# A change to a kernel

A Trainium2 kernel in Tile. Each change is traced through the code before it is run; then its result is given, and at the end why.

## The inputs

From the reference program:

~~~python
D_MODEL = 1024
BATCH = 1
SEQ = 1024
DEPTH = 1
M_HEADS = 4
M_HEAD_DIM = 128
M_WIDTH = M_HEADS * M_HEAD_DIM
M_CHUNK = 128
CONV_WIDTH = 4
N_HEADS = 8
N_KV_GROUPS = 2
N_REP = N_HEADS // N_KV_GROUPS
N_HEAD_DIM = 64
N_WIDTH = N_HEADS * N_HEAD_DIM
N_KV_WIDTH = N_KV_GROUPS * N_HEAD_DIM
CMP_BLOCK = 32
CMP_STRIDE = 16
CMP_HIDDEN = 2 * N_HEAD_DIM
SEL_BLOCK = 64
SEL_TOPK = 16
WINDOW = 512
NSA_Q_BLOCK = 64
REL_BUCKETS = 32
REL_MAX_DIST = 1024
N_BRANCH = 2
BRANCH_WIDTH = 512
D_FF = -(-8 * D_MODEL // (3 * 256)) * 256
RMS_EPS = 1e-6
BIG = 1e9
IN_SIZES = (M_WIDTH, M_WIDTH, M_WIDTH, M_WIDTH, M_HEADS, M_HEADS,
            N_WIDTH, 6 * N_KV_WIDTH, 3 * N_HEADS, N_BRANCH * D_MODEL)
D_IN_TOTAL = sum(IN_SIZES)
kernel_name = 'hybrid_mlstm_nsa_block'
_drawn_inputs = setup_inputs
def setup_inputs(seed: int = 0) -> dict:
    key = jax.random.key(seed)
    ks = jax.random.split(key, 20)
    nrm = lambda k, shape, scale: jax.random.normal(k, shape, jnp.float32) * scale
    x = nrm(ks[0], (BATCH, SEQ, D_MODEL), 1.0)
    g_norm_mix = 1.0 + nrm(ks[1], (DEPTH, D_MODEL), 0.02)
    w_in = nrm(ks[2], (DEPTH, D_MODEL, D_IN_TOTAL), D_MODEL ** -0.5)
    b_in = nrm(ks[3], (DEPTH, D_IN_TOTAL), 0.02)
    b_fgate = jnp.linspace(3.0, 6.0, M_HEADS, dtype=jnp.float32)[None, :] + nrm(ks[4], (DEPTH, M_HEADS), 0.1)
    conv_qk = nrm(ks[5], (DEPTH, CONV_WIDTH, 2 * M_WIDTH), CONV_WIDTH ** -0.5)
    g_mlstm_head = 1.0 + nrm(ks[6], (DEPTH, M_WIDTH), 0.02)
    pe_cmp = nrm(ks[7], (DEPTH, 2, CMP_BLOCK, N_HEAD_DIM), 0.1)
    w_cmp1 = nrm(ks[8], (DEPTH, 2, CMP_BLOCK * N_HEAD_DIM, CMP_HIDDEN), (CMP_BLOCK * N_HEAD_DIM) ** -0.5)
    w_cmp2 = nrm(ks[9], (DEPTH, 2, CMP_HIDDEN, N_HEAD_DIM), CMP_HIDDEN ** -0.5)
    rel_bias = nrm(ks[10], (REL_BUCKETS, N_HEADS), 0.5)
    w_branch = nrm(ks[11], (DEPTH, N_BRANCH, BRANCH_WIDTH, D_MODEL), BRANCH_WIDTH ** -0.5)
    w_out = nrm(ks[12], (DEPTH, D_MODEL, D_MODEL), D_MODEL ** -0.5)
    g_norm_ffn = 1.0 + nrm(ks[13], (DEPTH, D_MODEL), 0.02)
    w_gate = nrm(ks[14], (DEPTH, D_MODEL, D_FF), D_MODEL ** -0.5)
    w_up = nrm(ks[15], (DEPTH, D_MODEL, D_FF), D_MODEL ** -0.5)
    w_down = nrm(ks[16], (DEPTH, D_FF, D_MODEL), D_FF ** -0.5)
    g_final = 1.0 + nrm(ks[17], (D_MODEL,), 0.02)
    return {'x': x, 'g_norm_mix': g_norm_mix, 'w_in': w_in, 'b_in': b_in, 'b_fgate': b_fgate,
            'conv_qk': conv_qk, 'g_mlstm_head': g_mlstm_head, 'pe_cmp': pe_cmp, 'w_cmp1': w_cmp1,
            'w_cmp2': w_cmp2, 'rel_bias': rel_bias, 'w_branch': w_branch, 'w_out': w_out,
            'g_norm_ffn': g_norm_ffn, 'w_gate': w_gate, 'w_up': w_up, 'w_down': w_down, 'g_final': g_final}
def setup_inputs(seed=0):
    import zlib
    import numpy as np
    out = dict(_drawn_inputs(seed))
    spreads = {}
    factors = {'g_norm_mix': 4.534,
     'g_mlstm_head': 21.504,
     'pe_cmp': 4.225,
     'g_norm_ffn': 3.835,
     'g_final': 8.282,
     'b_in': 3.006}
    for name, (base, spread) in spreads.items():
        noise = np.random.default_rng([zlib.crc32(name.encode()), seed]).standard_normal(out[name].shape)
        drawn = base * np.exp(spread * noise) if base else spread * noise
        out[name] = __import__('jax').numpy.asarray(drawn.astype(out[name].dtype))
    for name, factor in factors.items():
        out[name] = (out[name] * factor).astype(out[name].dtype)
    return out
~~~

## The kernel

This version passes the check below. Parts that the changes do not touch are left out, as marked.

~~~python
from contextlib import ExitStack
import concourse.bass as bass
import concourse.tile as tile
from concourse import mybir
from concourse._compat import with_exitstack
from concourse.masks import make_identity
F32 = mybir.dt.float32
F32R = mybir.dt.float32r
AF = mybir.ActivationFunctionType
ALU = mybir.AluOpType
PSUM = bass.MemoryType.PSUM
P = 128
T = 1024
NT = 8
# ... lines 15 to 18 left out
NH = 8
# ... lines 20 to 27 left out
RW = 1920
# ... lines 29 to 33 left out
NTH = 3
NMB, NMX, NMC = 4, 0, 10
FB_ = 400
NZ_ = 14
SB0_ = 0
# ... lines 39 to 44 stand in the diff
WB_ = 120
MA_ = (60, 60, 60, 60)
KB_ = 20
EXPLN = "natural_log_exp_and_others"
def cast32(ap):
    return ap.bitcast(F32)
class Buf:
    def __init__(self, ap=None, prior=(), make=None):
        self.make = make
        self.ap, self.prior, self.w, self.r, self.over = ap, list(prior), [], [], False
        self.bank = None
class Step:
    def __init__(self, alts, fn, deps, writes, lat, rank, after):
        self.alts, self.fn, self.deps, self.writes = dict(alts), fn, deps, writes
        self.lat, self.rank, self.after, self.end, self.eng = lat, rank, after, None, None
class Plan:
    HOP, GAP, LOOK = 190.0, 120.0, {"PE": 16, "SP": 200, "ACT": 200, "DVE": 200, "Pool": 200}
    def __init__(self, banks, **clock):
        self.clock = dict({"PE": 0.0, "ACT": 0.0, "DVE": 0.0, "Pool": 0.0, "SP": 0.0}, **clock)
# ... lines 64 to 67 left out
    def buf(self, keys=(), ap=None, prior=(), make=None):
        b = Buf(ap, prior, make)
        for k in keys:
            p = self.at.get(k)
            if p is not None and p not in b.prior:
                b.prior.append(p)
            self.at[k] = b
        return b
    def step(self, alts, fn, reads=(), writes=(), lat=0.0, after=0.0, fill=False):
        deps = {d for b in reads for d in b.w} | {d for b in writes for d in b.w + b.r}
        for b in writes:
            if not b.w:
                for p in b.prior:
                    p.over = True
                    deps |= set(p.w + p.r)
        if any(b.over for b in (*reads, *writes)):
            raise RuntimeError("a region is used after it was given away")
        st = Step(alts, fn, deps, writes, lat, self.n - self.boost, after)
# ... lines 86 to 93 left out
    def free_banks(self):
        out = []
        for k in self.banks:
            if k[1] is None:
                out.append((0.0, k))
                continue
# ... lines 100 to 103 left out
    def ready(self, st, eng, free, first):
        t = st.after
        need = sum(1 for b in st.writes if b.ap is None and b.make is None)
# ... lines 107 to 115 left out
    def run(self):
        free = self.free_banks()
        while any(self.todo.values()) or self.fill:
# ... lines 119 to 125 left out
            for e, q in self.todo.items():
                c = self.clock[e]
                for n, st in enumerate(q[:self.LOOK[e]]):
                    r = self.ready(st, e, free, n == 0)
                    if r is None:
                        continue
# ... lines 132 to 138 left out
            for b in st.writes:
                if b.ap is None and b.make is not None:
                    b.ap = b.make()
# ... lines 142 to 154 left out
def body(ctx, tc, a, out, stop=None, dbg=None):
# ... lines 156 to 171 left out
    att = att_stack.enter_context(tc.tile_pool(name="att", bufs=1, side="right"))
# ... lines 173 to 175 left out
    VHA = att.tile([P, NT, 4, P], F32R, name="VHA", tag="VHL")
# ... lines 177 to 180 left out
    d_rep = [tc.dram_tile([P, RW], F32, name=f"d_rep{h}") for h in range(NH)]
    d_row = tc.dram_tile([NH, RW], F32, name="d_row")
# ... lines 183 to 193 left out
    class Stream:
# ... lines 195 to 216 left out
        def split(self, upto, pool=False):
            while self.ns <= min(upto, len(self.jobs) - 1):
# ... lines 219 to 222 left out
                if scale:
                    nc.scalar.activation(v, v, AF.Copy, scale=scale)
# ... lines 225 to 229 left out
                nc.scalar.activation(hi, v, AF.Copy)
                if pool:
                    m = v.shape[1]
                    for z in range(0, m, 2):
                        zs = slice(z, min(m, z + 2))
# ... lines 235 to 246 left out
    def split_evict(hi, lo, src):
        nc.scalar.activation(hi, src, AF.Copy)
# ... lines 249 to 285 left out
    d_vh = tc.dram_tile([P, NT * 4 * P], F32, name="d_vh")
    d_u = [tc.dram_tile([2, P, 4, P], F32, name=f"d_u{j}") for j in range(4)]
    d_mx = {k: [tc.dram_tile([P, T], F32, name=f"d_m{k}{j}") for j in range(4)] for k in "qkvo"}
    with ExitStack() as sa:
        ap_ = sa.enter_context(tc.tile_pool(name="stA", bufs=1, reuse_waits="tile"))
# ... lines 291 to 301 left out
        RL, RT = (ap_.tile([P, NH], F32R, name=f"rel{n}") for n in range(2))
# ... lines 303 to 317 left out
        def place(nm):
# ... lines 319 to 328 left out
            if k == "v":
                if "V" not in region:
                    region["V"] = att.tile([P, 4096], F32, name="VW", tag="VHL")
# ... lines 332 to 337 left out
            return two(gtile(nm[:2])[:, 1024 * n:1024 * n + 1024])
        def gtile(g):
            if g not in region:
                region[g] = ap_.tile([P, 2304], F32, name="R" + g, tag=g)
            return region[g]
        pA = Plan(BANK, ACT=900.0, DVE=1000.0, PE=1000.0, Pool=700.0, SP=700.0)
        landed = []
        V = (("DVE", 700.0),)
        ANY = (("DVE", 700.0), ("Pool", 1800.0))
        ENG = {"DVE": nc.vector, "Pool": nc.gpsimd}
        def stp(eng, cost, fn, reads=(), writes=(), **kw):
            return pA.step(((eng, cost),), lambda e: fn(), reads, writes, **kw)
        def load(eng, kb, parts, reads, writes, cost=450.0, after=0.0):
            q = {"SP": nc.sync, "ACT": nc.scalar, "Pool": nc.gpsimd}[eng]
            def go(e):
                for d_, s_ in parts:
                    q.dma_start(d_() if callable(d_) else d_, s_() if callable(s_) else s_)
                n = len(landed)
                t = st.end + ((2300.0 if kb > 100 else 1500.0) if st.end < 30000.0 else 2200.0 if eng != "Pool" else 4500.0)
                if eng != "Pool" and n >= 8:
                    t = max(t, landed[n - 8][0])
                big = [x for x in landed if x[1]]
                if kb > 100:
                    t = max([t] + [x[0] for x in big[-1:]]) + (3.06 if st.end < 30000.0 else 3.0) * kb
                if eng != "Pool" or kb > 100:
                    landed.append((t, kb > 100))
                st.lat = t - st.end
            st = pA.step(((eng, cost),), go, reads, writes, after=after)
            return st
        K = lambda ap=None, keys=(), make=None, prior=(): pA.buf(keys, ap, prior, make)
# ... lines 368 to 378 left out
        def act(cost, out_, x, fn, reads, writes, **kw):
            return stp("ACT", cost, lambda: nc.scalar.activation(out_(), x(), fn, **kw), reads, writes)
# ... lines 381 to 387 left out
        b_BB, b_rows = [K(BB) for _ in range(3)], [K(rows) for _ in range(9)]
        b_st = [K(stage[:, :, z]) for z in (slice(0, 128), slice(128, 280), slice(280, 288))]
        b_p0h, b_p0l = [K(p0h), K(p0h)], [K(p0l), K(p0l)]
# ... lines 391 to 396 left out
        def piece(nm, z):
            return K(None, keys=[(nm, z)], make=lambda: place(nm)[:, z, :], prior=prior_of(nm, z))
        def slot(nm, make=None):
# ... lines 400 to 413 left out
        def idle(n, cost=850.0):
# ... lines 415 to 504 left out
        def p0(i):
            ps = K()
            cs = slice(P * i, P * i + P)
            u = ub[i]
            ph, pl_ = p0h, p0l
            if i == 0:
# ... lines 511 to 513 left out
                for h in range(2):
                    stp("PE", 600.0, lambda h=h: prods(UTH, ph, range(4 * h, 4 * h + 4), True, False), [u[h], b_p0h[h]], [ps])
                stp("PE", 1070.0, lambda: prods(UTL, ph, range(KT), False, False), u[2:4], [ps])
                for h in range(2):
                    stp("PE", 535.0, lambda h=h: prods(UTH, pl_, range(4 * h, 4 * h + 4), False, True), [b_p0l[h]], [ps])
            else:
# ... lines 520 to 522 left out
                stp("PE", 3210.0, go, u + b_p0h + b_p0l, [ps])
            vt = VT[:, i % 2, 0:256].rearrange("p (n d) -> p n d", n=4)
            vb, hb = K(vt, keys=[("vt", i % 2)]), K(VHA, keys=[("vh", i)])
# ... lines 526 to 528 left out
            stp("Pool", 300.0, lambda: nc.gpsimd.tensor_copy(GT[:, i, :], VT[:, i % 2, 256:288]), [vb], [b_GT])
            act(430.0, lambda: VHA[:, i, :, 0:64], lambda: vt, AF.Copy, [vb], [hb])
            ew((("Pool", 1100.0),), lambda: VHA[:, i, :, 64:128], lambda: vt, lambda: cast32(VHA)[:, i, :, 0:64], ALU.subtract, [vb], [hb])
# ... lines 532 to 538 left out
        def fsplit(q, j, src, reads):
            if q == 4:
                i = 2 * j + 1
                cs = slice(P * i, P * i + P)
                b = K(True, prior=[ub[i][0], ub[i][2]])
# ... lines 544 to 549 left out
            act(630.0, lambda: hi, src, AF.Copy, reads, [b])
            ew(ANY, lambda: lo, src, lambda: cast32(hi), ALU.subtract, reads, [b])
        def forms(j):
            p12, p22 = ptb[2 * j + 1]
            fsb[3, j] = ub[2 * j + 1][1::2]
            cs = slice(P * (2 * j + 1), P * (2 * j + 2))
            us = ub[2 * j + 1][0::2]
            load("SP", 512, [(d_u[j][z], cast32((UTH, UTL)[z])[:, 0:4, cs]) for z in range(2)], us, [dub[j]])
            c, t1, t2, t4 = (piece(nm, z) for nm in ("g00", "g01") for z in range(2))
            at = lambda b: (lambda: four(b.ap))
            c11, c21 = cpy[2 * j, 0], cpy[2 * j, 1]
            act(480.0, at(c), at(p12), AF.Copy, [p12], [c])
# ... lines 562 to 570 left out
        load("ACT", 4, [(grow, a["g_norm_mix"].rearrange("(o c) -> o c", o=1))], (), [b_g])
        load("ACT", 64, [(ident, a["cst"][:, 0:P])], (), [b_id])
        load("SP", 512, [(stage[:, :, 0:128], wk[:, :, C_VS:C_VS + P])], (), [b_st[0]], cost=1000.0)
        load("Pool", 32, [(stage[:, :, 280:288], wk[:, :, C_MI:C_MI + 8])], (), [b_st[2]], cost=700.0)
        load("Pool", 1, [(relt[64 * z:64 * z + 32, :], a["rel_bias"]) for z in range(2)], (), [b_relt], cost=1120.0)
        load("SP", 650, [(stage[:, :, 128:280], wk[:, :, C_VW:C_VW + 152])], (), [b_st[1]], cost=1000.0)
        load_x(1)
        load_x(2)
        for z, (d_, s_) in enumerate(((BB[:, 0:128], bin_[C_VS:C_VS + P]), (BB[:, 128:280], bin_[C_VW:C_VW + 152]), (BB[:, 280:288], bin_[C_MI:C_MI + 8]))):
            load("Pool", 70, [(d_, s_.partition_broadcast(P))], (), [b_BB[z]], cost=580.0, after=8500.0)
# ... lines 581 to 607 left out
        def merge_steps(t, names, over=None):
            rn, hn_, ln_ = names
            rb = slot(rn)
            load("SP", 512, [(lambda: rb.ap.rearrange("p a (k c) -> p (a k) c", c=P), wcols(win, C_MG + P * t))], (), [rb], cost=1000.0)
            if over:
                hb, lb = (slot(nm, make=mk) for nm, mk in zip((hn_, ln_), over))
# ... lines 614 to 616 left out
            act(1080.0, lambda: v8(hb), lambda: v8(rb), AF.Copy, [rb], [hb])
# ... lines 618 to 623 left out
            pA.step((("DVE", 1390.0), ("Pool", 3500.0)), low, [rb, hb], [lb])
            return hb, lb, v8
        def merge_part(t, part, mt, o, reads, fill=True, w=512):
            hb, lb, v8 = mt
            ps, ts_ = K(), slice(w * part, w * part + w)
# ... lines 629 to 632 left out
            load("SP", 256, [(d_mg[t][:, ts_], lambda: o.ap)], [o], [K(True)])
# ... lines 634 to 640 left out
        RB, SB_, OB, keep = {}, {}, {}, {}
        LO, HI = slice(0, P), slice(P, 2 * P)
        rows4 = lambda b: b.ap.rearrange("p a (k c) -> p (a k) c", k=2)
        def load_raw(m, khs=(0, 1)):
# ... lines 645 to 647 left out
            for kh in khs:
                b = RB[m, kh] = slot(RAWS[m].split()[kh])
                ks = slice(4 * kh, 4 * kh + 4)
# ... lines 651 to 655 left out
                load("SP", 512, parts, (), [b], cost=900.0)
        def sums(m, n):
# ... lines 658 to 668 left out
            elif n == 2:
                b = piece("x3", m % 2)
# ... lines 671 to 679 left out
        def prep(m, q):
# ... lines 681 to 688 left out
            b = OB[m, q] = slot(nm)
            pA.boost = PB_ if nop[0] <= 8 else 0
            act(630.0, lambda: four(b.ap[:, 0, :]), src, AF.Copy, [r], [b])
# ... lines 692 to 700 left out
        def out_piece(m, z=0):
            n = turn.setdefault(m, 0)
            if m >= NP - 2:
                return piece(("g00", "g01")[n // 2], n % 2)
            return piece(order4[n], z)
        def store(kb, parts, b, d):
            load("SP", kb, parts, [b] if isinstance(b, Buf) else b, [d])
        def finish(m, blk, ps, other):
# ... lines 709 to 732 left out
            else:
                total(760.0, v, x)
                if kind in "cv":
                    d_, db = (d_kc[col], dstc[col]) if kind == "c" else (d_mx["v"][j], dst["v", j])
                    store(256, [(par(d_, r), lambda: four(x.ap))], x, db)
                else:
                    y = out_piece(m, 1)
                    f = -0.125 if kind == "n" else 1.0
                    stp("ACT", 630.0, lambda: nc.scalar.activation(fr(y.ap), x.ap, AF.Copy, scale=f), [x], [y])
# ... lines 742 to 747 left out
                    for d_, t_ in zip(ds_, (y, x)):
                        store(256, [(par(d_, r), lambda t_=t_: four(t_.ap))], t_, db)
            turn[m] += 1
        def conv(m, col):
# ... lines 752 to 758 left out
            stp("ACT", 1080.0, lambda: nc.scalar.activation(flat(c.ap), flat(w.ap), AF.Copy, scale=tap(3)), [w, b_c], [c])
# ... lines 760 to 765 left out
        def product(m, q, part=None):
            o = OB[m, q]
            ps = pb.setdefault((m, q), K())
            js = slice(0, 4) if part is None else slice(2 * part, 2 * part + 2)
            cs = slice(P * js.start, P * js.stop)
# ... lines 771 to 780 left out
            if q == 1:
                c = v[1] = piece("x0", m % 2)
                act(520.0, lambda: c.ap, lambda: ps.ap, AF.Copy, [ps], [c])
            elif q == 2:
                finish(m, (0, 0), ps, v[1])
            elif q == 6:
                v[2] = piece("x1", m % 2)
                add(v[2], v[1])
            elif q == 7:
                v[3] = piece("x2", m % 2)
# ... lines 791 to 805 left out
        rv = lambda v, n: v.rearrange("(n c) -> n c", c=P)
        pA.boost = -300
        for z, (d_, s_) in enumerate(((rows[0:16, :], rv(bin_[0:2048], 16)), (rows[16:20, :], rv(bin_[C_NQ:C_NQ + 512], 4)),
                       (rows[20:26, :], rv(bin_[C_KV:C_KV + 768], 6)), (rows[26:42, :], rv(bin_[C_MG:C_MG + 2048], 16)),
                       (rows[R_CV:R_CV + 32, :], a["conv_qk"].rearrange("j (n c) -> (j n) c", c=P)),
# ... lines 811 to 817 stand in the diff
        stp("DVE", 300.0, lambda: nc.vector.tensor_copy(COLS, pm.ap[:, 0:N_ROW]), [pm], [b_c])
        pA.boost = -M0_
        mA = merge_steps(0, ("r0", "w0", "w2"))
        pA.boost = 0
        tile(1)
        for j in range(4):
# ... lines 824 to 831 left out
            merge_part(0, j, mA, K(RG0[:, 2048:2304], keys=[("mo", 0)], prior=b_st), lambda n, j=j: [x for i in (2 * j, 2 * j + 1) for x in (ub[i][0::2] if n >= 4 else ub[i][1::2])], fill=False, w=256)
# ... lines 833 to 843 left out
        def gates():
# ... lines 845 to 859 left out
            pA.todo["DVE"][-1].deps |= set(b_GT.w) | {b_rows[7].w[0]}
# ... lines 861 to 904 left out
            load("Pool", 16, [(d_M, M), (d_S, si)], gs, [b_MS], cost=1200.0)
            sd = d_S[:, P - 1:P]
            load("Pool", 16, [(DEC, bass.AP(tensor=sd.tensor, offset=sd.offset, ap=[[0, P], [P, 32]]))], [b_MS], [b_dec], cost=700.0)
            P_(lambda: nc.tensor.transpose(pq.ap[:, 0:32], g, ident[0:32, 0:32]), pq, gs)
            P_(lambda: nc.tensor.transpose(pq.ap[:, 32:64], em, ident[0:32, 0:32]), pq, gs)
            def cols():
# ... lines 911 to 916 stand in the diff
            parts = [(lambda r=r: oh.ap[r:r + 33, 0:RW], a["oh"]) for r in (0, 64)]
            stp("Pool", 2000.0, lambda: nc.gpsimd.memset(cast32(oh.ap)[32:64, 0:RW], 0.0), (), [oh])
            load("Pool", 500, parts, (), [oh], cost=1200.0)
            def halves():
                nc.vector.tensor_copy(RL[0:64], relt[0:64])
# ... lines 922 to 933 stand in the diff
            if not cmp_:
                v = cmp_["t"] = att.tile([P, 512], F32R, name="CMP", tag="cmp")
                cmp_["v"] = v[:, 0:256].rearrange("p (g c) -> p g c", g=2)
                cmp_["kh"], cmp_["kl"] = (v[:, z:z + 128].rearrange("p (g c) -> p g c", g=2) for z in (256, 384))
            return cmp_[nm]
        w2, hsv = MSC[:, 258:514].rearrange("p (j c) -> p j c", j=2), MSC[:, 722:848]
        b_w2, b_hs, b_cmp = K(w2, prior=small), K(hsv, prior=small + [sb_[i] for i in range(NT)]), K(True, prior=b_vt)
        def compress_0():
            load("SP", 64, [(w2[:, j, 64 * r:64 * r + 64], a["w_cmp2"][j]) for j in range(2) for r in range(2)], (), [b_w2], cost=1000.0)
            stp("DVE", 250.0, lambda: nc.vector.memset(cast32(cmp_view("t")), 0.0), (), [b_cmp])
        def compress(j):
            b6 = lambda n: (place("v0"), region["V"][:, 1024 * n:1024 * n + 2048])[1]
            kb = K(None, keys=[(nm, z) for nm in ("v0", "v1") for z in range(2)], make=lambda: b6(0), prior=prior_of("v0", 0))
# ... lines 947 to 952 left out
            load("SP", 1000, parts, [dstc[j]], [kb], cost=2000.0)
            ph = K()
            for z in range(4):
                wb, fb_ = piece("v2", z % 2), piece("v3", z % 2)
                wv = lambda wb=wb: wb.ap.rearrange("p (o c) -> p o c", c=P)
                fl = lambda fb_=fb_: fb_.ap[:, 0:8 * NCMP].rearrange("p (o g c) -> p o g c", o=4, g=2)
                load("SP", 256, [(wv, a["w_cmp1"][j].rearrange("(o p) c -> p o c", p=P)[:, 4 * z:4 * z + 4, :])], (), [wb], cost=600.0)
# ... lines 960 to 973 left out
                stp("PE", 220.0, lambda: nc.tensor.matmul(po.ap[:, 0:126], w2[:, 0, :], hsv, start=True, stop=True), [b_w2, b_hs], [po])
# ... lines 975 to 983 left out
            act(350.0, hi, p3, AF.Copy, [po], [b_cmp])
            ew((("DVE", 250.0),), lo, p3, lambda: cast32(hi()), ALU.subtract, [po], [b_cmp])
        ubr = []
        def restore():
            ubr.extend([x for i in range(NT) for n, x in enumerate(ub[i]) if not (i % 2 and n % 2 == 0)])
            for j in range(4):
                cs = slice(P * (2 * j + 1), P * (2 * j + 2))
                b = K(True, prior=fsb[4, j])
                load("Pool", 512, [((UTH, UTL)[z][:, 0:4, cs], d_u[j][z]) for z in range(2)], [dub[j]], [b], cost=1400.0)
# ... lines 993 to 995 left out
        def head_load(h, keys):
            for key in keys:
                n = "qkvMoS".index(key)
                b = HB[h, n] = slot(HS[h][n]) if HS[h][n] else HB[h, 2]
                if key in "MS":
                    r0 = (d_M if key == "M" else d_S)[8 * h:8 * h + 1, :]
                    src = bass.AP(tensor=r0.tensor, offset=r0.offset, ap=[[0, P], [1, T]])
                    load("SP", 512, [(lambda b=b: flat(b.ap), src)], [b_MS], [b], cost=600.0)
                else:
                    load("SP", 512, [(lambda b=b: flat(b.ap), d_mx[key][h])], [dst[key, h]], [b], cost=600.0)
        v8c = lambda b: b.ap.rearrange("p a (c t) -> p (a c) t", t=P)
        def values(h):
            MVb = HB[h, "MV"] = slot(f"x{2 * (h % 2)}")
            MV = XR[:, 2 * (h % 2)].rearrange("p (c t) -> p c t", t=MD + 1)
            stp("Pool", 250.0, lambda: nc.gpsimd.memset(MV[:, :, MD:MD + 1], 1.0), (), [MVb])
            for z in range(2):
# ... lines 1012 to 1016 left out
                stp("ACT", 560.0, lambda pv=pv, z=z: nc.scalar.activation(MV[:, 4 * z:4 * z + 4, 0:MD], four(pv.ap), AF.Copy), [pv], [MVb])
        def scale_q(h):
            SB, q = HB[h, 5], HB[h, 0]
            for z in range(4):
                zs = slice(2 * z, 2 * z + 2)
                stp("Pool", 900.0, lambda zs=zs: nc.gpsimd.tensor_tensor(v8c(SB)[:, zs], v8c(q)[:, zs], v8c(SB)[:, zs], ALU.mult), [q], [SB])
        def mask(h):
            MB = HB[h, 3]
            for z in range(4):
                zs = slice(2 * z, 2 * z + 2)
                stp("Pool", 900.0, lambda zs=zs: nc.gpsimd.tensor_tensor(v8c(MB)[:, zs], causal[:, None, :].to_broadcast([P, 2, P]), v8c(MB)[:, zs], ALU.subtract), b_rows[8:9], [MB])
        b_dvh = K(True)
        load("Pool", 2048, [(d_vh, cast32(VHA).rearrange("p i n c -> p (i n c)"))], b_vh, [b_dvh], cost=700.0)
# ... lines 1030 to 1033 left out
        for n, (m, q) in enumerate(seq):
# ... lines 1035 to 1040 left out
                    load_raw(m + 1)
                prep(m, q)
            if (m, q) == (NP - 2, 1):
                table("sigmoid_and_others")
                stp("ACT", 340.0, lambda: nc.scalar.activation(GT[:, :, 0:24], GT[:, :, 0:24], AF.Sigmoid), tabs[-1:], [b_GT])
# ... lines 1046 to 1052 stand in the diff
                compress_0()
                compress(0)
            if (m, q) == (5, 3):
                compress(1)
            if (m, q) == (8, 3):
# ... lines 1058 to 1063 left out
        SC = {}
        def ring(nm, aps, prior):
            SC[nm] = [aps, 0, prior]
        def take(nm):
            aps, n, prior = SC[nm]
            SC[nm][1] += 1
            k = (nm, n % len(aps))
            x = aps[n % len(aps)]
# ... lines 1072 to 1079 stand in the diff
        def core(h):
            q, k, v, MB, so, SB = (HB[h, n] for n in range(6))
            v8 = v8c
            xs = lambda n: XR[:, n].rearrange("p (c t) -> p c t", t=MD + 1)
            MVb, ndb = HB[h, "MV"], slot(f"x{2 * (h % 2) + 1}")
            MV, nd = xs(2 * (h % 2)), xs(2 * (h % 2) + 1)
            ss = take("ss")
            pas, PT, KW, CN = {}, {}, {}, take("CN")
            def st_a(c):
# ... lines 1089 to 1093 left out
                E_, PT[c], KW[c] = take("E"), take("PT"), take("KW")
                stp("ACT", 400.0, lambda: nc.scalar.activation(E_.ap, v8(MB)[:, c, :], AF.Exp, bias=GCOL[:, 8 * h + c:8 * h + c + 1]), [MB, b_gc, tabs[-1]], [E_])
                stp("DVE", 290.0, lambda: nc.vector.tensor_tensor(PT[c].ap, pa_.ap[:, 0:128], E_.ap, ALU.mult), [pa_, E_], [PT[c]])
                def kw(e):
                    if e == "DVE":
                        nc.vector.tensor_scalar(KW[c].ap, pa_.ap[:, 128:256], E_.ap[:, 127:128], None, ALU.mult)
                    else:
                        nc.scalar.activation(KW[c].ap, pa_.ap[:, 128:256], AF.Copy, scale=E_.ap[:, 127:128])
                pA.step((("DVE", 340.0), ("ACT", 340.0)), kw, [pa_, E_], [KW[c]])
            def st_b(c):
# ... lines 1104 to 1106 left out
                stp("PE", 225.0, lambda: nc.tensor.matmul(o(pn), PT[c].ap, v_, start=True, stop=c == 0), [PT[c], MVb], [pn])
                if c > 0:
                    stp("PE", 225.0, lambda: nc.tensor.matmul(o(pn), v8(SB)[:, c, :], CN.ap, start=False, stop=True), [SB, CN], [pn])
                if c < NT - 1:
                    pu = K()
                    stp("PE", 225.0, lambda: nc.tensor.matmul(o(pu), KW[c].ap, v_, start=True, stop=True), [KW[c], MVb], [pu])
# ... lines 1113 to 1116 left out
                stp("ACT", 290.0, lambda: nc.scalar.activation(nd[:, c, :], o(pn), AF.Copy), [pn], [ndb])
# ... lines 1118 to 1150 left out
            for half in range(2):
                hs = slice(4 * half, 4 * half + 4)
# ... lines 1153 to 1159 left out
            load("SP", 512, [(d_ym[h], lambda: flat(so.ap))], [so], [K(True)])
        def merge_B(t, names):
            mB = merge_steps(t, names)
            for z in range(2):
                merge_part(t, z, mB, piece("g00", z), lambda n: ubr if n == 4 else [])
# ... lines 1165 to 1190 left out
        nr = slot("r0", make=lambda: wpl.tile([P, T], F32, name="rawS", tag="raw", bufs=3).rearrange("p (n m) -> p n m", n=KT))
        load("SP", 512, [(lambda: nr.ap, wcols(win, C_MG + P * (NMB + 1)))], (), [nr], cost=1000.0)
# ... lines 1193 to 1196 left out
        VHL = att.tile([P, NT, 4, P], F32R, name="VHL", tag="VHL")
# ... lines 1198 to 1200 left out
    def fm_tile(n, psp, dtag, dbufs, evict, pool=False, deep=False, mark=False, steps=()):
        wh, wl = ws.get(n)
        for half in range(2):
            ps = psp.tile([P, 512], F32, name=f"d{n}_{half}", tag=dtag, bufs=dbufs)
            ts_ = slice(512 * half, 512 * half + 512)
# ... lines 1206 to 1220 left out
    def merge_tile(j, sp, psp, bufs, tag="mg", tbufs=1):
        def evict(ps, half):
            hs = slice(512 * half, 512 * half + 512)
# ... lines 1224 to 1233 left out
    def load_pair(p):
# ... lines 1235 to 1241 left out
        if p % 2 == 0:
            for j in (1, 0):
# ... lines 1244 to 1246 left out
                gs = slice(64 * g, 64 * g + 64)
                for t_, d_ in ((kh, d_kh), (kl, d_kl)):
                    for z in range(2):
                        nc.gpsimd.dma_start(t_[64 * z:64 * z + 64, :, 0:P], d_[j][gs, :].rearrange("p (b c) -> p b c", c=P))
# ... lines 1251 to 1254 left out
        for r in range(2):
            h = 2 * p + r
            f = kq.tile([P, T], F32, name=f"FB{h}", tag=f"FB{r}", bufs=1)
            w = kq.tile([P, 640], F32, name=f"FW{h}", tag=f"FW{r}", bufs=1)
            for t_, o_, n_ in ((f, 127, T), (w, FX + 127, 640)):
                d_ = d_rep[h][0:1, :]
                qf.dma_start(t_, bass.AP(tensor=d_.tensor, offset=d_.offset + o_, ap=[[RW - 1, P], [1, n_]]))
# ... lines 1262 to 1268 stand in the diff
        def c_dense():
            for j in range(NMB + NMX, NMB + NMX + NMC):
                yield from merge_tile(j, cp, psC, 1)
        order = (0, 7, 1, 6, 2, 5, 3, 4)
# ... lines 1273 to 1277 left out
        def s_job(u, kind, r):
            p, i = units[u]
            g = p // 2
            cs = slice(P * i, P * i + P)
# ... lines 1282 to 1316 left out
            def low():
                for e_, s_, f_, q, b in rows_:
                    nc.vector.tensor_tensor_reduce(e_, s_, f_, 1.0, 1.0e29, ALU.add, ALU.min, nx[:, q, b:b + 1])
            def exp():
                for e_, s_, f_, q, b in rows_:
                    nc.scalar.activation(e_, e_, AF.Exp, bias=nx[:, q, b:b + 1], scale=-1.0, accum_out=sm[:, q, b:b + 1])
            return low, exp
        def scale(u, part):
            p, i = units[u]
            sl = slice(0, 3, 2) if part == 0 else slice(1, 2)
            gt = GT[:, i, 6 * p:6 * p + 6].rearrange("p (r b) -> p r b", b=3)[:, :, sl]
            def first():
                rs, sm = RS[u][:, :, sl], SUM[u][:, :, sl]
                nc.vector.scalar_tensor_tensor(rs, sm, 1.0e-30, gt, ALU.max, ALU.mult)
                nc.vector.reciprocal(rs, rs)
            def one(b, r, eng="DVE"):
                n = (ncmp(i), P * (i + 1), P * nwin(i))[b]
                e = EX[u, "c"][:, r, 0:n] if b == 0 else EX[u, "w" if b == 2 else "s", r][:, 0:n]
                if eng == "ACT":
                    nc.scalar.activation(e, e, AF.Copy, scale=RS[u][:, r, b:b + 1])
# ... lines 1337 to 1352 left out
        def t_job(u, gi, grp, last):
# ... lines 1354 to 1364 left out
            def high():
                hl.append(cp.tile([P, 2, 2 * P], F32R, name=f"TH{u}_{gi}", tag="TH", bufs=NTH))
                nc.scalar.activation(hl[0][:, 0:m], pt[:, 0:m], AF.Copy)
# ... lines 1368 to 1370 left out
            def pv():
# ... lines 1372 to 1374 left out
                for z, (b, kb) in enumerate(grp):
                    if b == 0:
                        vv = VHC[:, g, :]
                    else:
                        vv = VHL[:, kb + (max(0, i - 4) if b == 2 else 0), 2 * (b - 1) + g, :]
# ... lines 1380 to 1382 left out
                if last:
                    os_ = cp.tile([P, 256], F32, name=f"os{u}", tag="os", bufs=2)
                    def out_copy():
                        nc.scalar.activation(os_, po, AF.Copy)
# ... lines 1387 to 1397 left out
        LAT, LATE = 180.0, 380.0
# ... lines 1399 to 1514 left out
        dstate = {"gate": 0.0}
# ... lines 1516 to 1518 left out
        def place_dense(t):
# ... lines 1520 to 1526 left out
            end = max(t, dstate["gate"]) + 3 * MM
# ... lines 1528 to 1532 left out
            gate = 0.0
            if kk == 7:
                clock["ACT"] = max(clock["ACT"], end + LAT) + 580.0
                gate = clock["ACT"] + LAT
                if half == 1:
                    gate = max(gate, split_end.get(tile_ + 1, 0.0) + LAT)
            dstate["gate"] = gate
# ... lines 1540 to 1542 left out
        while any(queues.values()):
            best = None
            for e in queues:
                cand = None
                for op in queues[e][:LOOK[e]]:
                    r = ready(op, e)
                    if r is None:
                        continue
                    st = max(r, clock[e])
                    if op.alt and op.alt[0] == e and clock["DVE"] < st:
                        continue
# ... lines 1554 to 1556 left out
                if e == "PE" and not dn["done"]:
                    dst = max(clock["PE"], dstate["gate"])
# ... lines 1559 to 1564 left out
            if op is None:
                place_dense(st)
                continue
# ... lines 1568 to 1619 left out
    with ExitStack() as se:
# ... lines 1621 to 1624 left out
        ring = [q1_tile(n, F32)[:, 2 * z:2 * z + 2, :].rearrange("p a c -> p (a c)") for n in (4, 0, 1) for z in range(2)]
        ys, sgs = {}, {}
        def load_y(*kk):
            for k in kk:
                ys[k] = []
                for src in [d_ym[k]] if k < 4 else [d_yn[0][k - 4], d_yn[1][k - 4]]:
                    ys[k].append(ring.pop(0))
                    ring.append(ys[k][-1])
                    nc.sync.dma_start(ys[k][-1], src[:, :])
        def split_y(k):
            y, *more = ys.pop(k)
            for y2 in more:
                nc.vector.tensor_tensor(y, y, y2, ALU.add)
            for half in range(2):
                hs = slice(512 * half, 512 * half + 512)
                split_evict(YH[:, k, hs], YL[:, k, hs], y[:, hs])
        def load_gates(d, half):
            hs = slice(512 * half, 512 * half + 512)
            sgs[d, half] = [gring.tile() for b in range(2)]
            for b in range(2):
                nc.sync.dma_start(sgs[d, half][b], d_mg[8 * b + d][:, hs])
# ... lines 1646 to 1652 stand in the diff
                    f()
                if (n, z) == (1, 9):
                    gring, late = early, gring
                    for half in range(2):
                        load_gates(0, half)
                    gring = late
        W = {}
        def branch(d, half, b):
            hs = slice(512 * half, 512 * half + 512)
# ... lines 1662 to 1669 left out
        def gate(d, half, b, ps, sg, hs, join=True):
            nc.vector.tensor_tensor(sg[b], ps, sg[b], ALU.mult)
            if b == 1 and join:
                blend(d, half)
        def blend(d, half):
            sg, hs = sgs.pop((d, half)), slice(512 * half, 512 * half + 512)
# ... lines 1676 to 1678 left out
        for half in range(2):
            load_gates(1, half)
        for d in range(2):
            W[d] = ws.get(j_br[d])
        ws.dma(j_br[2])
# ... lines 1684 to 1696 stand in the diff
            gate(d, half, b, *x)
            if n == 5:
                gring.n = 0
                gring, late = early, gring
                load_gates(2, 0)
                gring = late
        for d in range(2, 8):
            n = j_br[d]
            W[d] = ws.get(n)
            for half in range(2):
# ... lines 1707 to 1716 left out
                for b in range(2):
                    x = branch(d, half, b)
                    gate(d, half, b, *x, False)
                    if b == 0:
                        continue
# ... lines 1722 to 1744 left out
    ENG = {"DVE": nc.vector, "Pool": nc.gpsimd}
    ANY = (("DVE", 600.0), ("Pool", 1230.0))
# ... lines 1747 to 1750 left out
    def act(cost, out_, x, fn, reads, writes, **kw):
        return pl.step((("ACT", cost),), lambda e: nc.scalar.activation(out_(), x(), fn), reads, writes, **kw)
    def split_steps(hi, lo, src, reads, writes, lo_alts=V, hi_cost=520.0):
        act(hi_cost, hi, src, AF.Copy, reads, writes)
        ew(lo_alts, lo, src, lambda: cast32(hi()), ALU.subtract, reads + writes, writes)
    landed = []
    def dma(dst, src, reads=(), writes=(), kb=256, lat=2000.0, behind=None):
# ... lines 1758 to 1765 left out
        st = pl.step((("SP", 430.0),), go, reads, writes)
# ... lines 1767 to 1770 left out
    def slot_ap(n, dt):
        if n < 16:
            if n not in held or held[n].dtype != dt:
                held[n] = q2p.tile([P, 2, 512], dt, name=f"sl{n}_{len(held)}", tag=f"sl{n}", bufs=1)
# ... lines 1775 to 1785 left out
    def slot_buf(n, dt=F32):
        return pl.buf(keys_of(n), make=lambda: slot_ap(n, dt))
    def piece(c):
        n, z = divmod(c, 2)
        k = keys_of(n)
        h = len(k) // 2
        return pl.buf(k[h * z:h * z + h], make=lambda: slot_ap(n, F32)[:, z, :])
    def pieces(n):
        return [piece(2 * n + z) for z in range(2)]
# ... lines 1795 to 1798 left out
    QT = {5: 0, 7: 2, 6: 4}
# ... lines 1800 to 1807 left out
    for n in range(4):
# ... lines 1809 to 1811 left out
        act(950.0, lambda wh=wh: wh.ap, lambda rb=rb: rb.ap, AF.Copy, [rb], [wh])
# ... lines 1813 to 1815 left out
    dma(lambda: gFb.ap.rearrange("p a c -> p (a c)"), lambda: a["g_norm_ffn"].partition_broadcast(P), (), [gFb], kb=512)
    stb = [pl.buf((), sml) for _ in range(NT)]
    def wout(hf, i):
        ps = pl.buf()
        cs = slice(P * i, P * i + P)
# ... lines 1821 to 1837 left out
    LEFT, RIGHT = slice(0, 512), slice(512, 1024)
    h0, done = [], {}
    hdr = [pl.buf((), True) for _ in range(NT)]
    def left(i):
        b = piece(16 + i)
        h0.append(b)
        rows = slice(P * i, P * i + P)
# ... lines 1845 to 1851 left out
    def feats(i):
        pl.boost = 40
        b = fb[i] = slot_buf(12 + i % 3)
        half = lambda z: (lambda: b.ap[:, z, :])
        rows = slice(P * i, P * i + P)
# ... lines 1857 to 1863 left out
        for z in range(2):
            pl.step((("ACT", 520.0),), lambda e, z=z: nc.scalar.activation(
                half(z)(), h0[i].ap if z == 0 else half(1)(), AF.Copy, scale=sml[:, i, 4:5]), [stb[i], h0[i]], [b])
# ... lines 1867 to 1873 left out
    def fsplit(q, j, src, reads):
        if q in (5, 6, 7):
            keys = [("Q1", c, j) for c in range(4 * QT[q], 4 * QT[q] + 8)]
        else:
            kh, r = {1: (0, 0), 2: (1, 0), 3: (1, 1), 4: (0, 1)}[q]
            keys = [("UT", 2 * j + r, kh)]
        b = fsb[q, j] = pl.buf(keys, True)
        split_steps(lambda: blk(q)[0][:, :, j], lambda: blk(q)[1][:, :, j], src, reads, [b], V)
    def mixes(j):
# ... lines 1883 to 1888 left out
        c, t1, t2, t4 = (piece(x) for x in (16 + 2 * j, 17 + 2 * j, s0, s0 + 1))
        act(480.0, at(c), at(p12), AF.Copy, [p12], [c])
# ... lines 1891 to 1924 left out
    LO, HI = slice(0, P), slice(P, 2 * P)
    RB, SB_, OB = {}, {}, {}
# ... lines 1927 to 1939 left out
    def sums(m, n):
# ... lines 1941 to 1951 left out
        elif n == 2:
            b = piece(2 + m % 2)
# ... lines 1954 to 1962 left out
    def prep(m, q):
# ... lines 1964 to 1971 left out
        b = OB[m, q] = slot_buf(OSLOT[j % 6], F32R)
# ... lines 1973 to 1975 left out
    def finish(m, blk, ps, other):
        s_, w = divmod(m, 2)
        r, c = blk
        if w:
            t = piece(11 + ncount["u"] % 3)
            ncount["u"] += 1
        else:
            t = piece(20 + 2 * r + c)
        ew(V, lambda: t.ap, lambda: ps.ap, lambda: other.ap, ALU.add, [ps, other], [t])
        if w == 0:
            act(520.0, lambda: t.ap, lambda: t.ap, AF.Silu, (), [t])
            sil[s_, blk] = t
        else:
            g = sil[s_, blk]
            ew(PREP, lambda: t.ap, lambda: t.ap, lambda: g.ap, ALU.mult, [g], [t])
            dma(lambda: d_gu[2 * s_ + r][:, 512 * c:512 * c + 512], lambda: t.ap, [t], [gub[2 * s_ + r]])
    pb = {}
    def product(m, q, part=None):
        o = OB[m, q]
        ps = pb.setdefault((m, q), pl.buf())
        js = slice(0, 4) if part is None else slice(2 * part, 2 * part + 2)
        cs = slice(P * js.start, P * js.stop)
# ... lines 1998 to 2197 left out
def constants():
# ... lines 2199 to 2206 left out
    oh = np.zeros((33, RW), np.float32)
# ... lines 2208 to 2218 left out
def kernel(**inputs):
# ... lines 2220 to 2226 left out
    for k, v in data.items():
        arrays[f"in_{k}"] = v
        aps[k] = nc.dram_tensor(f"in_{k}", v.shape, mybir.dt.from_np(v.dtype), kind="ExternalInput").ap()
# ... lines 2230 to 2234 left out
~~~

## The check

Each version is built for the chip and then run in the instruction-level simulator with its race detector on. The run must end, and the outputs must be finite and agree with the reference within bounds. A version can fail by a data race, a semaphore race, a deadlock, NaN or inf, wrong values, a read of memory that it has not written, or a refusal by the build. The simulator fills memory that was never written with NaN and refuses most reads of bytes that still belong to an earlier tile. Tile gives a tile its slot at its first write; tiles of one tag take their slots in the order in which the code first writes them, while other ready work may be reordered; a deadlock over slots is found when the kernel is built.

## Change 1, to the kernel above

~~~diff
--- before.py
+++ after.py
@@ -39,6 +39,7 @@
 K0_ = 60
 NB_ = {1: 60, 2: 20}
 M0_ = 30
+RA_ = 13000.0
 PB_ = 100
 UB_ = 100
 CB_ = 120
@@ -811,7 +812,7 @@
                        (rows[R_GH:R_GH + 4, :], rv(a["g_mlstm_head"], 4)),
                        (rows[R_PE:R_PE + 32, :], a["pe_cmp"].rearrange("j (o w) d -> (j o) (w d)", w=2)),
                        (BF, a["b_fgate"].partition_broadcast(P)), (causal, a["cst"][:, P:2 * P]))):
-            load("Pool", 16, [(d_, s_)], (), [b_rows[z]], cost=560.0, after=22000.0)
+            load("Pool", 16, [(d_, s_)], (), [b_rows[z]], cost=560.0, after=RA_)
         pA.boost = 0
         pm, b_c = K(), K(COLS)
         stp("PE", 120.0, lambda: nc.tensor.transpose(pm.ap[:, 0:N_ROW], rows, ident[0:N_ROW, 0:N_ROW]), b_rows + [b_id], [pm], after=28000.0)
@@ -911,6 +912,7 @@
                 nc.vector.tensor_copy(GCOL, pq.ap[:, 0:32])
                 nc.vector.tensor_scalar(ECOL, pq.ap[:, 32:64], float(MD ** 0.5), None, ALU.mult)
             stp("DVE", 350.0, cols, [pq], [b_gc])
+        b_tail, b_drow = {}, K(True)
         def bias_rows():
             oh = K(None, keys=[(f"v{n}", z) for n in range(4) for z in range(2)], make=lambda: att.tile([P, 4096], F32R, name="VO", tag="VHL"), prior=b_vh)
             b_rl = K(RL)
@@ -922,12 +924,13 @@
                 nc.vector.tensor_copy(RT, relt)
                 nc.vector.tensor_tensor(RL[64:128], relt[64:128], cast32(RT)[64:128], ALU.subtract)
             stp("DVE", 400.0, halves, [b_relt], [b_rl])
-            for z in range(4):
-                sl = slice(RW // 4 * z, RW // 4 * z + RW // 4)
-                pb_, rr = K(), piece("x3", z % 2)
-                stp("PE", 220.0, lambda pb_=pb_, sl=sl: nc.tensor.matmul(pb_.ap[0:NH, 0:RW // 4], RL[0:97], oh.ap[0:97, sl], start=True, stop=True), [b_rl, oh], [pb_])
-                act(620.0, lambda rr=rr: rr.ap[0:NH, 0:RW // 4], lambda pb_=pb_: pb_.ap[0:NH, 0:RW // 4], AF.Copy, [pb_], [rr])
-                load("Pool", 15, [(d_row[:, sl], lambda rr=rr: rr.ap[0:NH, 0:RW // 4])], [rr], [K(True)], cost=560.0)
+            for z in range(8):
+                sl, r = slice(RW // 8 * z, RW // 8 * z + RW // 8), 1 + z % 2
+                pb_, rr = K(), K(None, keys=[("tail", r)], make=lambda r=r: gtile(f"g{r}")[0:NH, 2048:2048 + RW // 8], prior=(b_p0h, b_p0l)[r - 1])
+                b_tail[r] = [rr]
+                stp("PE", 110.0, lambda pb_=pb_, sl=sl: nc.tensor.matmul(pb_.ap[0:NH, 0:RW // 8], RL[0:97], oh.ap[0:97, sl], start=True, stop=True), [b_rl, oh], [pb_, rr])
+                act(350.0, lambda rr=rr: rr.ap, lambda pb_=pb_: pb_.ap[0:NH, 0:RW // 8], AF.Copy, [pb_], [rr])
+                load("SP", 15, [(d_row[:, sl], lambda rr=rr: rr.ap)], [rr], [b_drow], cost=450.0)
         small = b_BB + b_rows[:7] + [b_relt]
         cmp_ = {}
         def cmp_view(nm):
@@ -1046,7 +1049,7 @@
                 stp("DVE", 1360.0, lambda: nc.vector.reciprocal(GT[:, :, 0:24], GT[:, :, 0:24]), (), [b_GT])
             product(m, q)
             if q == 3 and 1 < m < NP - 2:
-                load("SP", 983, [(d_rep[m - 2], d_row[m - 2, :].partition_broadcast(P))], [OB[m, q]], [K(True)], cost=700.0)
+                load("SP", 983, [(d_rep[m - 2], d_row[m - 2, :].partition_broadcast(P))], [OB[m, q], b_drow], [K(True)], cost=700.0)
             if (m, q) == (NP - 1, 4):
                 restore()
             if (m, q) == (3, 3):
@@ -1072,8 +1075,8 @@
             return K(None if callable(x) else x, keys=[k], make=x if callable(x) else None, prior=prior if k not in pA.at else ())
         tail = lambda r, z: (lambda: gtile(f"g{r}")[:, 2048 + P * z:2048 + P * z + P])
         ring("E", [tail(0, 0), tail(0, 1)], b_st)
-        ring("PT", [tail(1, 0), tail(1, 1)], b_p0h)
-        ring("KW", [tail(2, 0), tail(2, 1)], b_p0l)
+        ring("PT", [tail(1, 0), tail(1, 1)], b_p0h + b_tail[1])
+        ring("KW", [tail(2, 0), tail(2, 1)], b_p0l + b_tail[2])
         ring("CN", [MSC[:, 129 * z:129 * z + 129] for z in range(2)], small)
         ring("ss", [MSC[:, 514 + 32 * z:546 + 32 * z].rearrange("p (a c) -> p a c", a=4) for z in range(2)], small)
         ring("jk", [MSC[:, 594 + 64 * z:658 + 64 * z].bitcast(mybir.dt.bfloat16) for z in range(2)], small + [sb_[i] for i in range(NT)])
@@ -1262,7 +1265,8 @@
             FB[h], FW[h] = f, w
     load_pair(0)
     behind(0)
-    nc.gpsimd.dma_start(VHL.rearrange("p i n c -> p (i n c)"), d_vh[:, :])
+    for z in (slice(0, 512), slice(512, 4096)):
+        nc.gpsimd.dma_start(VHL.rearrange("p i n c -> p (i n c)")[:, z], d_vh[:, z])
     with ExitStack() as sc:
         cp = sc.enter_context(tc.tile_pool(name="stC", bufs=1, reuse_waits="tile"))
         psC = sc.enter_context(tc.tile_pool(name="psC", bufs=1, space=PSUM, reuse_waits="tile"))
@@ -1646,7 +1650,7 @@
         early = Pieces([q1_tile(3, F32)[:, z, :] for z in range(4)])
         plan_y = {(0, 0): [lambda: load_y(0, 1, 2, 3)], (0, 2): [lambda: load_y(4)], (0, 8): [lambda: split_y(0)],
                   (0, 10): [lambda: split_y(1), lambda: load_y(5)], (0, 13): [lambda: split_y(2)], (1, 1): [lambda: split_y(3), lambda: load_y(6)],
-                  (1, 7): [lambda: split_y(4), lambda: load_y(7)], (1, 12): [lambda: split_y(5)]}
+                  (1, 7): [lambda: split_y(4), lambda: load_y(7)], (1, 12): [lambda: split_y(5)], (1, 14): [lambda: split_y(6)]}
         for n, j in enumerate(range(NMB + NMX + NMC, 16)):
             for z, _ in enumerate(merge_tile(j, gring, psD, 8)):
                 for f in plan_y.get((n, z), ()):
@@ -1684,13 +1688,7 @@
         for n, (d, half, b) in enumerate(FIRST):
             x = branch(d, half, b)
             if n == 0:
-                gate(d, half, b, *x)
-                split_y(6)
-                continue
-            if n == 1:
-                gate(d, half, b, *x)
                 split_y(7)
-                continue
             if n == 6:
                 ws.split(j_br[2])
                 ws.dma(j_br[3])
~~~

### Trace

1. The hunks, in order.
- `RA_ = 13000.0`: a new planner constant.
- The nine Pool loads into `rows`, `BF`, `causal` get `after=RA_` in place of 22000; buffers `b_rows[0..8]`.
- `b_tail` and `b_drow = K(True)` are created.
- `bias_rows`: 8 trips of 240 columns replace 4 of 480; staging moves from the `x3` pieces to `gtile("g1")`/`gtile("g2")[0:8, 2048:2288]`; the store to `d_row` moves from Pool to SP and writes `b_drow`.
- The `d_rep` load also reads `b_drow`.
- Rings `PT` and `KW` get `b_tail[1]`, `b_tail[2]` as extra priors.
- The `VHL` reload from `d_vh` becomes two DMAs.
- `plan_y` gains `(1, 14): split_y(6)`.
- In the `FIRST` loop, `split_y(7)` moves to `n == 0`, before the gate; two `continue` branches go.

2. `RA_`. `after` enters only through `t = st.after` in `ready`, so it moves the point at which the planner emits the loads. The transpose still lists `b_rows + [b_id]` as reads and keeps `after=28000.0`. Could the earlier DMAs land on bytes of `rows` still in other use? `b_rows` are `K(rows)` with no prior, so the plan never held them behind an earlier user at either time. The definition of `rows` is left out. The reader is ordered by the `reads` list in `deps`.

3. Indices of the new loop. `RW // 8` = 240. Trip z=0: `sl` = 0:240, r=1. z=1: 240:480, r=2. z=4: 960:1200, r=1. z=7: 1680:1920, r=2. The eight slices cover `RW` = 1920 exactly. The tile is `[P, 2304]` and the staging view ends at column 2288, inside it. `rr.ap` is `[8, 240]`, the shape of `pb_.ap[0:NH, 0:240]` and of `d_row[:, sl]`. The matmul writes 240 fp32 columns, within one bank of 512, with `start=True, stop=True`, so it overwrites. No new tile is added: `gtile` returns `region[g]` or creates the same tile the rings would.

4. Legality of the new operands. The activation reads PSUM and writes an F32 SBUF view starting at partition 0. The Trainium skill, "DMA: Bandwidth & Descriptors", ties a casting DMA to GpSimd; the moved store goes from the F32 tile `"R" + g` to the F32 `d_row`, so no cast is involved and `nc.sync` may issue it. Each row is a contiguous run of 960 bytes.

5. Does the staging area overwrite `p0h`/`p0l` while `p0` still reads them? The passing rings give `b_p0h` as prior of `tail(1, z)` and `b_p0l` as prior of `tail(2, z)`, which cover columns 2048:2304. The new buffer uses `prior=(b_p0h, b_p0l)[r - 1]`, the same pairing: r=1 takes `b_p0h`, r=2 takes `b_p0l`. The PE step lists `[pb_, rr]` as writes, so at the first write of `rr` the lines `p.over = True; deps |= set(p.w + p.r)` make it wait for every declared writer and reader of `p0h`/`p0l`. Does marking them over raise `"a region is used after it was given away"`? Only if a `p0(i)` step is declared after `bias_rows()`. The call site is left out. Its buffer `oh` takes `prior=b_vh`, the `hb` buffers that `p0` writes, and its memset already marks those over, so every `p0` is likely declared earlier.

6. The `b_dvh` load reads `b_vh`, so `bias_rows()` is called after that line, later than the last `p0`. The `ring` lines read `b_tail[1]` and `b_tail[2]`; they stand after the `seq` loop, whose `d_rep` load needs `d_row` from `m = 2`. Both keys are therefore filled before the rings are built.

7. Reuse of the two staging areas. Trip 2 takes key `("tail", 1)`, and `buf` appends trip 0's buffer to `prior`. Its matmul step then depends on trip 0's activation and on trip 0's store, which is in `p.r`. Emission follows `deps`, so the order written is store(0), matmul(2), activation(2), and Tile draws the write-after-read edge from the DMA read of `Rg1` to the activation. The last trips are z=6 (r=1) and z=7 (r=2), and `b_tail[r]` holds exactly those. `take` applies `prior` whenever `k not in pA.at`, which holds for both `("PT", 0)` and `("PT", 1)`; both overlap 2048:2288, and both wait for store(6). `KW` waits likewise for store(7).

8. A PE step with two writes. `need` counts only buffers with `b.ap is None and b.make is None`, which is `pb_` alone. `rr.ap` is made by `b.ap = b.make()` at that step, before the activation's lambda reads it. The bank assignment lines of `run` are left out. If `gtile` first creates `Rg1` here, its slot is given at the first write, by the activation; whether an older tile of tag `g1` or `g2` exists depends on the definitions of `p0h` and `place`, which are left out.

9. `b_drow`. All eight stores write it, so each depends on the one before and the `d_rep` load depends on all eight. Completion on the SP queue is not in issue order, so the read of `d_row[m - 2, :]` needs a wait: the stores are emitted first, and `d_row` is a `tc.dram_tile` whose read-after-write Tile tracks. The removed `x3` pieces drop out of that key chain; later `piece("x3", ...)` users link to their previous owner through `self.at`.

10. The `VHL` reload. Columns 0:512 are `i = 0`, columns 512:4096 are `i = 1..7`; `NT * 4 * P` = 4096 matches `d_vh`. The slices are disjoint, both stay on `nc.gpsimd`, which the F32 to F32R destination needs, and readers in `pv` are tracked against the tile.

11. `split_y(6)`. `load_y(6)` runs at (1, 1), so `ys[6]` exists. The ring has 6 pieces, s0..s5: k=0..3 take s0..s3, k=4 takes s4, s5, k=5 at (0, 10) takes s0, s1 after `split_y(0)`, `split_y(1)`; k=6 takes s2, s3 after `split_y(3)`; k=7 at (1, 7) takes s4, s5 after `split_y(4)`. No load order changes. The range is `range(14, 16)`, so n is 0 or 1. Does z reach 14? The yields of `merge_tile` are left out; the largest key in the passing plan is 13. Fourteen yields would skip the split and leave `YH[:, 6]` unwritten; `KT` = 8 steps per half over two halves, as `kk == 7` with `half == 1` in `place_dense` suggests, gives z up to 15.

12. The `FIRST` loop. At n=0, `branch` is emitted, then `split_y(7)`, then the common `gate`. In the passing code n=0 ran before splits 6 and 7 and n=1 before split 7, so neither reads those rows; later branches now follow both splits. The `continue` skipped the common `gate`, which those two branches had already called, and the tests for n=6 and n=5; `gate` still runs once per trip.

13. Weighing. No printed line shows a fault. The riskiest new access is the activation's write to `gtile(...)[0:NH, 2048:2288]`, closed by `prior=(b_p0h, b_p0l)[r - 1]` and by `b_p0h + b_tail[1]`, `b_p0l + b_tail[2]`. The residual risks are the unseen yield count behind `(1, 14)` and slot order under the shifted plan. The version is expected to pass.

Verdict before the run: it passes the check (chance of passing: 77 in 100).

### Result

The version passed the check.

## Why change 1 passed

A near version produced NaN or inf:

~~~text
NonfiniteError: d_row_92 has 122880 nan elements, 50%
~~~

From that version to this one:

~~~diff
--- before.py
+++ after.py
@@ -913,5 +913,5 @@
                 nc.vector.tensor_scalar(ECOL, pq.ap[:, 32:64], float(MD ** 0.5), None, ALU.mult)
             stp("DVE", 350.0, cols, [pq], [b_gc])
-        b_tail = {}
+        b_tail, b_drow = {}, K(True)
         def bias_rows():
             oh = K(None, keys=[(f"v{n}", z) for n in range(4) for z in range(2)], make=lambda: att.tile([P, 4096], F32R, name="VO", tag="VHL"), prior=b_vh)
@@ -931,5 +931,5 @@
                 stp("PE", 110.0, lambda pb_=pb_, sl=sl: nc.tensor.matmul(pb_.ap[0:NH, 0:RW // 8], RL[0:97], oh.ap[0:97, sl], start=True, stop=True), [b_rl, oh], [pb_, rr])
                 act(350.0, lambda rr=rr: rr.ap, lambda pb_=pb_: pb_.ap[0:NH, 0:RW // 8], AF.Copy, [pb_], [rr])
-                load("SP", 15, [(d_row[:, sl], lambda rr=rr: rr.ap)], [rr], [K(True)], cost=450.0)
+                load("SP", 15, [(d_row[:, sl], lambda rr=rr: rr.ap)], [rr], [b_drow], cost=450.0)
         small = b_BB + b_rows[:7] + [b_relt]
         cmp_ = {}
@@ -1050,5 +1050,5 @@
             product(m, q)
             if q == 3 and 1 < m < NP - 2:
-                load("SP", 983, [(d_rep[m - 2], d_row[m - 2, :].partition_broadcast(P))], [OB[m, q]], [K(True)], cost=700.0)
+                load("SP", 983, [(d_rep[m - 2], d_row[m - 2, :].partition_broadcast(P))], [OB[m, q], b_drow], [K(True)], cost=700.0)
             if (m, q) == (NP - 1, 4):
                 restore()
~~~

The weak point is the load `d_rep[m - 2] <- d_row[m - 2, :].partition_broadcast(P)`. The deciding rule comes from the code: `Plan` emits a step once its `deps` are met, and `step` builds `deps` from declared buffers. Tile orders a read behind writes traced before it, not behind writes traced later.

In the near version each of the eight stores wrote a fresh `K(True)`, and the load read only `OB[m, q]`. The planner could emit the load among the stores. The message fits: the broadcast view has 128 × 1920 = 245760 elements, and 122880 is 128 × 960, four slices of 240 columns. Likely four of the eight stores were not yet traced; the message names `d_row_92`, not the instruction.

This version gives every store `[b_drow]` as write and the load `[OB[m, q], b_drow]` as reads. So `{d for b in reads for d in b.w}` holds the load behind the stores, and Tile adds the completion wait.

The kernel before the change also had no such edge. It was likely protected in part by staging in `piece("x3", z % 2)`: `sums(m, 2)` takes one of the two keys, `("x3", m % 2)`, and so waited for the stores on that key, ahead of `OB[m, 3]`. The linking lines are left out, and this is not run.

On a chip. No chip run of this version is shown, and a pass in the simulator leaves that open.

The trace in hindsight. Step 9 decided it: the `d_rep` load depends on all eight stores through `b_drow`. It noted that the `x3` pieces leave their key chain, but not that this likely removed the old ordering of that load. Step 13 ranked the staging write as riskiest; the near version shows the `d_row` read was the place that broke.

Steps 2, 5, 6 and 8 rested on left-out lines (`rows`, `b_vh`, the call of `bias_rows()`, `run`), and step 11 guessed the yield count. The pass settles, for the build and the simulator, that `(1, 14)` is reached, that `b_tail` is filled before the rings, and that the slot order builds.

To carry over. When a change moves a staging buffer off a shared key in a kernel whose own planner picks the emission order, check that each later reader of the DRAM tile it feeds declares a buffer that all the stores write. Tile by itself does not order a read behind a write traced after it.
